# A change to a kernel

A Trainium2 kernel in raw Bass. Each change is traced through the code before it is run; then its result is given, and at the end why.

## The inputs

From the reference program:

~~~python
D_MODEL = 1024
BATCH = 1
SEQ = 1024
DEPTH = 1
DEC_BATCH = 1
DEC_SEQ = 256
PAST_LEN = 128
GRID_W = 64
BLOCK = 128
WINDOW = 128
ROPE_THETA = 10000.0
EPS = 1e-6
NEG_INF = -1e30
A_HEADS = 16
A_KV = 4
A_HD = 64
A_Q = A_HEADS * A_HD
A_KVW = A_KV * A_HD
B_HEADS = 8
B_KV = 2
B_HD = 128
B_Q = B_HEADS * B_HD
B_KVW = B_KV * B_HD
IN_COLS = A_Q + 2 * A_KVW + B_Q + 2 * B_KVW
IN_SPLITS = (A_Q, A_Q + A_KVW, A_Q + 2 * A_KVW, A_Q + 2 * A_KVW + B_Q, A_Q + 2 * A_KVW + B_Q + B_KVW)
N_BRANCH = 2
PK_HEADS = 8
N_KEYS = 128
N_EXPERTS = N_KEYS * N_KEYS
PK_DIM = 256
PK_HALF = PK_DIM // 2
PK_TOPK = 16
PEER_CHUNK = 128
kernel_name = 'hybrid_window_axial_peer_encoder'
_drawn_inputs = setup_inputs
def setup_inputs(seed: int = 0) -> dict:
    key = jax.random.key(seed)
    ks = jax.random.split(key, 20)
    f32 = jnp.float32
    D = D_MODEL
    def nrm(k, shape, scale):
        return jax.random.normal(k, shape, f32) * scale
    return {
        'x_prompt': nrm(ks[0], (BATCH, SEQ, D), 1.0),
        'x_sample': nrm(ks[1], (DEC_BATCH, DEC_SEQ, D), 1.0),
        'g_mix': 1.0 + nrm(ks[2], (DEPTH, D), 0.02),
        'w_in': nrm(ks[3], (DEPTH, D, IN_COLS), D ** -0.5),
        'w_gate': nrm(ks[4], (DEPTH, D, N_BRANCH * D), D ** -0.5),
        'b_gate': nrm(ks[5], (DEPTH, N_BRANCH * D), 0.02),
        'sink': nrm(ks[6], (DEPTH, A_HEADS), 0.5),
        'q_norm_g': 1.0 + nrm(ks[7], (DEPTH, B_HD), 0.02),
        'k_norm_g': 1.0 + nrm(ks[8], (DEPTH, B_HD), 0.02),
        'w_oa': nrm(ks[9], (DEPTH, A_Q, D), A_Q ** -0.5),
        'w_ob': nrm(ks[10], (DEPTH, B_Q, D), B_Q ** -0.5),
        'w_out': nrm(ks[11], (DEPTH, D, D), D ** -0.5),
        'g_ffn': 1.0 + nrm(ks[12], (DEPTH, D), 0.02),
        'w_query': nrm(ks[13], (DEPTH, D, PK_HEADS * PK_DIM), D ** -0.5),
        'sub_keys': nrm(ks[14], (DEPTH, PK_HEADS, 2, N_KEYS, PK_HALF), PK_HALF ** -0.5),
        'expert_u': nrm(ks[15], (DEPTH, N_EXPERTS, D), D ** -0.5),
        'expert_v': nrm(ks[16], (DEPTH, N_EXPERTS, D), PK_HEADS ** -0.5),
        'g_final': 1.0 + nrm(ks[17], (D,), 0.02),
    }
def setup_inputs(seed=0):
    import zlib
    import numpy as np
    out = dict(_drawn_inputs(seed))
    spreads = {}
    factors = {'g_mix': 4.646,
     'b_gate': 8.0,
     'sink': 8.0,
     'q_norm_g': 8.0,
     'k_norm_g': 8.0,
     'g_final': 8.251,
     'g_ffn': 8.0}
    for name, (base, spread) in spreads.items():
        noise = np.random.default_rng([zlib.crc32(name.encode()), seed]).standard_normal(out[name].shape)
        drawn = base * np.exp(spread * noise) if base else spread * noise
        out[name] = __import__('jax').numpy.asarray(drawn.astype(out[name].dtype))
    for name, factor in factors.items():
        out[name] = (out[name] * factor).astype(out[name].dtype)
    return out
~~~

## The kernel

This version passes the check below. Parts that the changes do not touch are left out, as marked.

~~~python
import concourse.bass as bass
from concourse import mybir
from contextlib import ExitStack
F32 = mybir.dt.float32
F32R = mybir.dt.float32r
I32 = mybir.dt.int32
U32 = mybir.dt.uint32
ALU = mybir.AluOpType
ACT = mybir.ActivationFunctionType
AXX = mybir.AxisListType.X
P = 128
D = 1024
KD = D // P
SAMPLE, PROMPT = 256, 1024
TOK = SAMPLE + PROMPT
NT = TOK // P
ST = SAMPLE // P
PT_ = PROMPT // P
AH, AKV, AD = 16, 4, 64
BH, BKV, BD = 8, 2, 128
A_SCALE = AD ** -0.5
B_SCALE = BD ** -0.5
QA, KA, VA, QB, KB, VB, GATE = 0, 1024, 1280, 1536, 2560, 2816, 3072
COLS = GATE + 2 * D
CW = 512
EPS = 1e-6
NEG = -1e30
ROPE_W = 2 * AD + 2 * BD
HEADS, KEYS, TOPK = 8, 128, 16
SLOTS = HEADS * TOPK
Q = 32
class Chain:
    def __init__(self, eng, sem):
        self.eng, self.sem = eng, sem
        self.base, self.i, self.per, self.n = 0, 0, 0, 0
    def __call__(self, ins):
        ins.then_inc(self.sem, 1)
        self.n += 1
        self.eng.wait_ge(self.sem, self.i * self.per + (self.base + self.n))
    def enter(self, i, per):
        self.base, self.n = self.base + self.n, 0
        self.i, self.per = i, per
    def leave(self, trips):
        assert self.n == self.per, (self.n, self.per)
        self.base += trips * self.per
        self.i, self.per, self.n = 0, 0, 0
# ... lines 47 to 51 left out
class Mem:
    def __init__(self, nc, ctx, sems, tag):
        self.nc, self.ctx, self.sems, self.tag = nc, ctx, sems, tag
    def sb(self, name, shape, dt=F32):
        return self.ctx.enter_context(self.nc.sbuf_tensor(f"{self.tag}_{name}", shape, dt))
    def ps(self, name, shape, dt=F32):
        return self.ctx.enter_context(self.nc.psum_tensor(f"{self.tag}_{name}", shape, dt))
    def sem(self, name):
        handle = self.nc.alloc_semaphore(name=f"{self.tag}_{name}")
        self.sems.append(handle)
        return handle
def release(nc, sems):
    nc.all_engine_barrier()
    nc.clear_and_free_semaphores(sems)
    nc.all_engine_barrier()
    sems.clear()
NB_ = 10
CHUNKS = COLS // CW
ORDER = (2, 3, 4, 5, 0, 1, 6, 7, 8, 9)
CHUNKS_AHEAD = 3
class Hidden:
    def __init__(self, nc, m, kept, tile, experts, g_final, x2, out, ring):
# ... lines 74 to 86 left out
        self.sum_ready, self.scaled, self.y_ready, self.stored = (m.sem(n) for n in ("sum_ready", "scaled", "y_ready", "stored"))
        self.gathered = self.weighed = 0
    def load(self, sp):
        for dst, src in zip((self.h, self.idx, self.g), self.kept):
            sp.dma_start(dst[:], src).then_inc(self.ld, 16)
    def load_last(self, sp, place):
        self.place = place
        sp.dma_start(place[:, 0, :], self.x2).then_inc(self.fin_ld, 16)
        sp.dma_start(place[:, 1, :], self.g_final.broadcast_to([P, D])).then_inc(self.fin_ld, 16)
    def store(self, sp):
        sp.wait_ge(self.y_ready, 1)
        sp.dma_start(self.out, self.place[:, 3, :]).then_inc(self.stored, 16)
        sp.wait_ge(self.stored, 16)
    def gather_upto(self, pool, slots):
        while self.gathered < slots:
            s = self.gathered
            self.gathered += 1
            if s == 0:
                pool.wait_ge(self.ld, 48)
            if s >= self.RING:
                pool.wait_ge(self.added, s - self.RING + 1)
            pool.sem_inc(self.passed, 1)
            self.nc.gpsimd.indirect_dma_start(
                out=self.ring[:, s % self.RING, :], out_offset=None, in_=self.experts,
                in_offset=bass.IndirectOffsetOnAxis(ap=self.idx[:, s:s + 1], axis=0)).then_inc(self.row_ld[s % self.RING], 16)
# ... lines 112 to 121 left out
    def add_of(self, dve, s, group):
        nc = self.nc
        if s % group == 0:
            c = slice(s, s + group)
            dve.wait_ge(self.gelued, s + group)
            nc.vector.tensor_tensor(self.w[:, c], self.ge[:, c], self.g[:, c], ALU.mult).then_inc(self.weighted, 1)
# ... lines 128 to 130 left out
        if s == 0:
            nc.vector.tensor_scalar(self.acc[:], v, w, None, ALU.mult).then_inc(self.added, 1)
        else:
            dve.wait_ge(self.added, s)
            nc.vector.scalar_tensor_tensor(self.acc[:], v, w, self.acc[:], ALU.mult, ALU.add).then_inc(self.added, 1)
    def finish(self, dve):
# ... lines 137 to 141 left out
        nc.vector.tensor_tensor_reduce(out=place[:, 3, :], in0=place[:, 2, :], in1=place[:, 2, :], scale=1.0,
                                       scalar=0.0, op0=ALU.mult, op1=ALU.add, accum_out=stat[:, 0:1]).then_inc(self.summed, 1)
# ... lines 144 to 146 left out
        nc.vector.scalar_tensor_tensor(place[:, 3, :], place[:, 2, :], stat[:, 2:3], place[:, 1, :],
                                       ALU.mult, ALU.mult).then_inc(self.y_ready, 1)
# ... lines 149 to 188 left out
def phase_norm(nc, sems, tag, nt, x, g_mix, ident_d, ident, eps, const_ld, eps_set, hT, load_weights):
    with ExitStack() as ctx:
        m = Mem(nc, ctx, sems, tag)
# ... lines 192 to 200 left out
        with nc.Block() as block:
            @block.sync
            def _(sp):
                for b in range(2):
                    sp.dma_start(xt[:, b, :], x[b * P:(b + 1) * P, :]).then_inc(x_ld[b], 16)
                sp.dma_start(grow[:], g_mix.broadcast_to([P, D])).then_inc(const_ld, 16)
                sp.dma_start(ident[:], ident_d).then_inc(const_ld, 16)
# ... lines 208 to 226 left out
            def _(dve):
                nc.vector.memset(eps[:], EPS).then_inc(eps_set, 1)
                link = Chain(dve, dve_chain)
                def square(t):
# ... lines 231 to 234 left out
                    nc.vector.tensor_tensor_reduce(out=sq[:, b, :], in0=xt[:, b, :], in1=xt[:, b, :], scale=1.0, scalar=0.0,
                                                   op0=ALU.mult, op1=ALU.add, accum_out=ss[:, b:b + 1]).then_inc(sum_ready, 1)
                def norm(t):
# ... lines 238 to 242 left out
                    nc.vector.scalar_tensor_tensor(ht[:, b, :], xt[:, b, :], rs[:, b:b + 1], grow[:],
                                                   ALU.mult, ALU.mult).then_inc(h_ready, 1)
# ... lines 245 to 251 left out
            def _(pe):
                pe.wait_ge(const_ld, 32)
                for t in range(nt):
                    pe.wait_ge(h_ready, t + 1)
                    if t >= 2:
                        pe.wait_ge(hT_ready, t - 1)
# ... lines 258 to 264 stand in the diff
        hT, w = given or (m.sb("hT", [P, KD, nt * P]), m.sb("w", [P, NL, KD, CW]))
        THERE = NL if given else 0
        ident = m.sb("ident", [P, P])
        eps = m.sb("eps", [P, 1])
        const_ld, eps_set = m.sem("const_ld"), m.sem("eps_set")
        w_ld = [m.sem(f"w_ld{b}") for b in range(NL)]
        wv = w_all.rearrange("(k p) c -> p k c", p=P)
# ... lines 272 to 274 left out
        if not given:
            phase_norm(nc, sems, tag, nt, x, g_mix, ident_d, ident, eps, const_ld, eps_set, hT,
                       lambda sp: [load_w(sp, c) for c in range(NL)])
        SG = 3
        BQK = 1280
        KRA = AKV * P
        stage = m.sb("stage", [P, SG, CW])
        kg = m.sb("kg", [P, BD])
        raw, tab = m.sb("raw", [P, RB, BQK + 256]), m.sb("tab", [P, RB, ROPE_W])
        ksq = m.sb("ksq", [P, BQK])
        kss, krt, rB = m.sb("kss", [P, NB_]), m.sb("krt", [P, NB_]), m.sb("rB", [P, nt, NB_])
# ... lines 286 to 290 left out
        mm_tile = m.sem("mm_tile")
        staged = [m.sem("staged_act"), m.sem("staged_dve")]
        stored = [m.sem(f"stored{s}") for s in range(SG)]
        kg_ld, pads_set, pads_stored = m.sem("kg_ld"), m.sem("pads_set"), m.sem("pads_stored")
        raw_ld = [m.sem(f"raw_ld{b}") for b in range(RB)]
# ... lines 296 to 302 stand in the diff
        KEY_LAG = 5 if nt > 4 else 3
        def key_tile(u, stage_of_key):
            t, off = divmod(u - (4 * nt + 1) - stage_of_key, STEP)
            return t if off == 0 and 0 <= t < nt else None
        with nc.Block() as block:
            @block.sync
            def _(sp):
                if given:
                    sp.dma_start(ident[:], ident_d).then_inc(const_ld, 32)
                if bg:
                    bg.load(sp)
                sp.dma_start(kg[:], k_norm_g.broadcast_to([P, BD])).then_inc(kg_ld, 16)
                sp.wait_ge(pads_set, 1)
                for at in (0, (nt + 1) * P):
                    sp.dma_start(kta_d[:, :, at:at + P], kT[:, 0:KRA].rearrange("p (h c) -> p h c", c=P)).then_inc(pads_stored, 16)
                for u in range(UNITS):
                    c, t = divmod(u, nt)
                    sp.wait_ge(staged[u % SIDES], u // SIDES + 1)
                    at = ORDER[c] * CW
                    sp.dma_start(proj[t * P:(t + 1) * P, at:at + CW], stage[:, u % SG, :]).then_inc(stored[u % SG], 16)
# ... lines 323 to 328 stand in the diff
                            sp.wait_ge(stored[(v * nt + k) % SG], 16 * ((v * nt + k) // SG + 1))
                        if k >= RB:
                            sp.wait_ge(kr_ready, k - RB + 1)
                        sp.dma_start(raw[:, b, 0:BQK], proj[rows, QB:VB]).then_inc(raw_ld[b], 16)
                        sp.dma_start(raw[:, b, BQK:], proj[rows, KA:VA]).then_inc(raw_ld[b], 16)
                        sp.dma_start(tab[:, b, :], rope[rows, :]).then_inc(raw_ld[b], 16)
                    if (k := key_tile(u, KEY_LAG + 1)) is not None:
                        sp.wait_ge(k_copied, 2 * (k + 1))
                        sp.dma_start(kta_d[:, :, (k + 1) * P:(k + 2) * P],
                                     kT[:, 0:KRA].rearrange("p (h c) -> p h c", c=P)).then_inc(k_stored, 16)
                        sp.dma_start(ktb_d[:, :, k * P:(k + 1) * P],
# ... lines 340 to 345 stand in the diff
                    bg.store(sp)
                for s in range(SG):
                    sp.wait_ge(stored[s], 16 * len(range(s, UNITS, SG)))
                sp.wait_ge(pads_stored, 32)
                sp.wait_ge(k_stored, 32 * nt)
                sp.wait_ge(rb_stored, 16)
            def leave(eng, copy, u, side):
                if u % SIDES == side:
                    eng.wait_ge(mm_tile, u + 1)
                    if u >= SG:
                        eng.wait_ge(stored[u % SG], 16 * (u // SG))
                    copy(stage[:, u % SG, :], acc[:, u % 4, :]).then_inc(staged[side], 1)
            @block.scalar
            def _(act):
                for u in range(UNITS):
# ... lines 361 to 364 left out
                    if (k := key_tile(u, 0)) is not None:
# ... lines 366 to 369 left out
                    if (k := key_tile(u, 1)) is not None:
                        act.wait_ge(kss_ready, k + 1)
                        if k:
                            act.wait_ge(rb_ready, k)
                        else:
                            act.wait_ge(eps_set, 1)
                        nc.scalar.activation(krt[:], kss[:], ACT.Sqrt, bias=eps[:], scale=1.0 / BD).then_inc(krt_ready, 1)
# ... lines 377 to 387 left out
            def _(dve):
# ... lines 389 to 391 left out
                nc.vector.memset(kT[:, 0:KRA], 0.0).then_inc(pads_set, 1)
                for u in range(UNITS):
# ... lines 394 to 397 left out
                    if (k := key_tile(u, 1)) is not None:
# ... lines 399 to 402 left out
                        nc.vector.reduce_sum(kss[:], ksq[:].rearrange("p (h c) -> p h c", c=BD), AXX).then_inc(kss_ready, 1)
                        link(rope_steps(nc.vector, link, ka[:], raw[:, b, BQK:], tmp[:],
                                        tab[:, b, 0:AD], tab[:, b, AD:2 * AD], AKV, 1))
                        if k >= RB:
                            dve.wait_ge(k_transposed, k - RB + 1)
                        for v in range(2):
                            nc.vector.tensor_copy(kr[:, b, 0:KRA].rearrange("p (h v c) -> p h v c", v=2, c=AD)[:, :, v, :],
                                                  ka[:].rearrange("p (h c) -> p h c", c=AD))
                    if (k := key_tile(u, 2)) is not None:
                        b = k % RB
                        dve.wait_ge(krt_ready, k + 1)
                        nc.vector.reciprocal(rB[:, k, :], krt[:]).then_inc(rb_ready, 1)
                        dve.wait_ge(rb_ready, k + 1)
                        if k == 0:
                            dve.wait_ge(kg_ld, 16)
                        keys = raw[:, b, BH * BD:BQK].rearrange("p (h c) -> p h c", c=BD)
                        kn3 = kn[:].rearrange("p (h c) -> p h c", c=BD)
                        for h in range(BKV):
                            last = nc.vector.scalar_tensor_tensor(kn3[:, h, :], keys[:, h, :], rB[:, k, BH + h:BH + h + 1], kg[:],
                                                                  ALU.mult, ALU.mult)
                        link(last)
                        rope_steps(nc.vector, link, kr[:, b, KRA:], kn[:], tmp[:],
                                   tab[:, b, 128:256], tab[:, b, 256:384], BKV, 2).then_inc(kr_ready, 1)
# ... lines 426 to 434 stand in the diff
                for u in range(UNITS):
                    c, t = divmod(u, nt)
                    if t == 0:
                        if c >= THERE:
# ... lines 439 to 445 left out
                    if (n := key_tile(u, KEY_LAG)) is not None:
# ... lines 447 to 452 left out
                        for h in range(AKV):
                            nc.tensor.transpose(tpA[:, h * P:(h + 1) * P], kr[:, b, h * P:(h + 1) * P], ident[:])
# ... lines 455 to 457 left out
def rope_steps(e, link, out, x, tmp, cos, sin, heads, sections):
    width = 64 * sections
    full = lambda ap: ap.rearrange("p (h c) -> p h c", c=width)
    e.tensor_tensor(full(out), full(x), cos.unsqueeze(1).to_broadcast([P, heads, width]), ALU.mult)
    for half in range(2):
        if sections == 1:
            cut = lambda ap, t: ap.rearrange("p (h t c) -> p h t c", t=2, c=32)[:, :, t, :]
            s = sin[:, half * 32:half * 32 + 32].unsqueeze(1).to_broadcast([P, heads, 32])
        else:
            cut = lambda ap, t: ap.rearrange("p (h s t c) -> p h s t c", s=sections, t=2, c=32)[:, :, :, t, :]
            s = sin.rearrange("p (s t c) -> p s t c", t=2, c=32)[:, :, half, :].unsqueeze(1).to_broadcast(
                [P, heads, sections, 32])
        last = e.tensor_tensor(cut(tmp, half), cut(x, 1 - half), s, ALU.mult)
    link(last)
    return e.tensor_tensor(out, out, tmp, ALU.add)
class Early:
    def __init__(self, nc, m, w):
        self.w0, self.ld, self.src = m.sb("w0", [P, KD, 512]), m.sem("ld"), w
    def load(self, sp):
        sp.dma_start(self.w0[:], self.src.rearrange("(k p) c -> p k c", p=P)[:, :, 0:512]).then_inc(self.ld, 16)
# ... lines 478 to 514 left out
def phase_attend(nc, tag, nt, proj, rope, masks, sink, q_norm_g, ident_d, state_d, mixed, bg=None, slots=0, early=None):
    sems = []
    with ExitStack() as ctx:
        m = Mem(nc, ctx, sems, tag)
        G, KEYS_B = nt, nt * P
# ... lines 520 to 523 left out
        ident, sinks, qg = m.sb("ident", [P, P]), m.sb("sinks", [P, AH]), m.sb("qg", [P, BD])
        kTA, kTB = m.sb("kTA", [P, AKV, (G + 2) * P]), m.sb("kTB", [P, BKV, KEYS_B])
        vA, vB = m.sb("vA", [P, G + 2, AKV * AD]), m.sb("vB", [P, nt, BKV * BD])
        rB = m.sb("rB", [P, nt, NB_])
        q, tab, mask = m.sb("q", [P, 2 * D]), m.sb("tab", [P, 2, ROPE_W]), m.sb("mask", [P, 2, 3 * P])
        qn, qtmp, qr = m.sb("qn", [P, D]), m.sb("qtmp", [P, D]), m.sb("qr", [P, 2 * D])
# ... lines 530 to 533 left out
        mx, nm, rsum, rinv = (m.sb(n, [P, 2, AH + BH]) for n in ("mx", "nm", "rsum", "rinv"))
        O, OT = m.sb("O", [P, 2 * D]), m.sb("OT", [P, 2 * D])
        Sa, Sb, tb, Op = m.ps("Sa", [P, 2, 512]), m.ps("Sb", [P, 1024]), m.ps("tb", [P, 2, 512]), m.ps("Op", [P, 2, 512])
        const_ld, state_ld, v_ld, pads_set = m.sem("const_ld"), m.sem("state_ld"), m.sem("v_ld"), m.sem("pads_set")
        q_ld = [m.sem(f"q_ld{b}") for b in range(2)]
        mask_ld = [m.sem(f"mask_ld{b}") for b in range(2)]
        q_ready, first_b_ready = m.sem("q_ready"), m.sem("first_b_ready")
        t_full, t_free = m.sem("t_full"), [m.sem("t_free_act"), m.sem("t_free_dve")]
        sa_full, sb_full = m.sem("sa_full"), m.sem("sb_full")
        nm_a, nm_b, prob_a_ready, prob_b_ready = m.sem("nm_a"), m.sem("nm_b"), m.sem("prob_a_ready"), m.sem("prob_b_ready")
# ... lines 544 to 550 stand in the diff
            return (i + 1, 0) if i + 1 < G else None
        def hidden(i, n):
            return slots + PER * i + n
        def source(name):
            u = fills.at(*name)
# ... lines 556 to 567 left out
        def empty(eng, copy, mine, name):
# ... lines 569 to 572 left out
            if kind == "q" and i >= 2:
                eng.wait_ge(sa_full, BH * (i - 1))
                eng.wait_ge(sb_full, BH * (i - 1))
            if kind == "a" and BH * i + name[2] // 2:
                eng.wait_ge(values_a, BH * i + name[2] // 2)
            if kind == "b" and BH * i + name[2]:
                eng.wait_ge(values_b, BH * i + name[2])
# ... lines 580 to 582 left out
        with nc.Block() as block:
            @block.sync
            def _(sp):
                def load(i):
                    b, rows = i % 2, slice(i * P, (i + 1) * P)
                    sp.dma_start(q[:, 0:D], proj[rows, QA:KA]).then_inc(q_ld[b], 16)
                    sp.dma_start(q[:, D:], proj[rows, QB:KB]).then_inc(q_ld[b], 16)
# ... lines 590 to 599 stand in the diff
                sp.dma_start(vA[:, 1:nt + 1, :], proj[:, VA:QB].rearrange("(t p) c -> p t c", p=P)).then_inc(v_ld, 16)
# ... lines 601 to 608 stand in the diff
                    if early and i == G - 4:
                        early.load(sp)
                    if i + 2 < G:
                        sp.wait_ge(q_ready, i + 2)
                        load(i + 2)
                        sp.wait_ge(nm_a, AH * (i + 1))
                        load_mask(i + 2)
                    for name in (("o", i, 1), ("o", i, 3)):
                        sp.wait_ge(t_free[fills.side(*name)], fills.done(*name))
                    sp.dma_start(mixed[i * P:(i + 1) * P, :], OT[:]).then_inc(ot_stored, 16)
                sp.wait_ge(ot_stored, 16 * G)
            @block.gpsimd
            def _(pool):
                link = Chain(pool, pool_chain)
                nc.gpsimd.memset(vA[:, 0, :], 0.0)
                nc.gpsimd.memset(vA[:, G + 1, :], 0.0)
# ... lines 625 to 631 stand in the diff
                                      tab[:, b, AD:2 * AD], AH, 1)
                def rope_b(i):
                    b = i % 2
                    three = lambda ap: ap.rearrange("p (h c) -> p h c", c=BD)
                    link(nc.gpsimd.tensor_tensor(three(qn[:]), three(q[:, D:]),
                                                 rB[:, i, 0:BH].unsqueeze(2).to_broadcast([P, BH, BD]), ALU.mult))
                    link(nc.gpsimd.tensor_tensor(three(qn[:]), three(qn[:]), qg[:].unsqueeze(1).to_broadcast([P, BH, BD]), ALU.mult))
# ... lines 639 to 645 stand in the diff
                    pool.wait_ge(state_ld, 32)
                    pool.wait_ge(v_ld, 32)
                    bg.gather_upto(pool, slots + bg.RING)
                for i in range(G):
                    if i + 1 < G:
                        link(rope_a(i + 1))
                        rope_b(i + 1)
                    if bg:
                        bg.gather_upto(pool, hidden(i, PER) + bg.RING)
            @block.scalar
            def _(act):
                def exp_a(i, g):
                    for h in (2 * g, 2 * g + 1):
                        act.wait_ge(nm_a, AH * i + h + 1)
                        nc.scalar.activation(prob_a[:, g % 2, h % 2, :], Sm[:, h % 2, :], ACT.Exp, bias=nm[:, i % 2, h:h + 1],
                                             accum_out=rsum[:, i % 2, h:h + 1]).then_inc(prob_a_ready, 1)
                def exp_b(i, g):
                    h = AH + g
                    act.wait_ge(nm_b, BH * i + g + 1)
# ... lines 665 to 692 left out
            def _(dve):
                link = Chain(dve, chain)
                def max_a(i, g):
                    dve.wait_ge(sa_full, BH * i + g + 1)
                    if BH * i + g:
                        dve.wait_ge(prob_a_ready, AH * i + 2 * g)
                    for h in (2 * g, 2 * g + 1):
# ... lines 700 to 703 left out
                        nc.vector.tensor_scalar(nm[:, i % 2, h:h + 1], mx[:, i % 2, h:h + 1], sinks[:, h:h + 1], -1.0,
                                                ALU.max, ALU.mult).then_inc(nm_a, 1)
                def max_b(i, g):
                    h = AH + g
                    dve.wait_ge(sb_full, BH * i + g + 1)
                    link(nc.vector.reduce_max(mx[:, i % 2, h:h + 1], Sb[:, 0:KEYS_B], AXX))
                    nc.vector.tensor_scalar(nm[:, i % 2, h:h + 1], mx[:, i % 2, h:h + 1], -B_SCALE, None, ALU.mult).then_inc(nm_b, 1)
                def divide(i, half):
                    for c, hs, full in ((half, slice(8 * half, 8 * half + 8), values_a),
                                        (2 + half, slice(AH + 4 * half, AH + 4 * half + 4), values_b)):
                        n = hs.stop - hs.start
                        dve.wait_ge(full, BH * i + 4 * half + 4)
# ... lines 716 to 718 left out
                        nc.vector.tensor_tensor(O[:, 512 * c:512 * c + 512].rearrange("p (h c) -> p h c", h=n),
                                                Op[:, c // 2, :].rearrange("p (h c) -> p h c", h=n),
                                                rinv[:, i % 2, hs].unsqueeze(2).to_broadcast([P, n, 512 // n]),
                                                ALU.mult).then_inc(o_free, 1)
                def move(*name):
                    empty(dve, nc.vector.tensor_copy, 1, name)
                def hide(i, place):
                    if not bg:
                        return
                    four, stage, n = place // 8 * 4, place // 4 % 2, place % 4
                    if stage == 0:
                        bg.dot_of(dve, hidden(i, four + n))
# ... lines 731 to 745 stand in the diff
                max_a(0, 0)
                max_b(0, 0)
                for i in range(G):
                    for g in range(BH):
# ... lines 750 to 772 left out
            def _(pe):
# ... lines 774 to 785 left out
                def queries(i, c):
                    if c == 0:
                        pe.wait_ge(q_ready, i + 1)
# ... lines 789 to 792 left out
                def scores_a(i, g):
                    if g % 4 == 0:
                        moved("q", i, g // 4)
                    if BH * i + g:
                        pe.wait_ge(nm_a, AH * i + 2 * g)
# ... lines 798 to 802 left out
                def scores_b(i, g):
                    if g % 4 == 0:
                        moved("q", i, 2 + g // 4)
                    if BH * i + g:
                        pe.wait_ge(prob_b_ready, BH * i + g)
# ... lines 808 to 812 left out
                def spread_a(i, g):
                    for s in range(2):
                        pe.wait_ge(prob_a_ready, AH * i + 2 * g + s + 1)
                        turn(("a", i, 2 * g + s), prob_a[:, g % 2, s, 0:3 * P])
                def spread_b(i, g):
                    pe.wait_ge(prob_b_ready, BH * i + g + 1)
                    for c in range(BANKS):
                        turn(("b", i, g, c), prob_b[:, 512 * c:512 * c + min(512, KEYS_B - 512 * c)])
                def values_of_a(i, g):
                    for h in (2 * g, 2 * g + 1):
                        moved("a", i, h)
                        if h % 8 == 0 and BH * i + g:
                            pe.wait_ge(o_free, 4 * i + 2 * (h // 8) - 1)
                        for t in range(3):
                            last = nc.tensor.matmul(Op[:, 0, h % 8 * AD:h % 8 * AD + AD], pT_a[:, h % 2, t * P:(t + 1) * P],
                                                    vA[:, i + t, h // 4 * AD:h // 4 * AD + AD], start=(t == 0), stop=(t == 2))
                    last.then_inc(values_a, 1)
                def values_of_b(i, g):
                    for c in range(BANKS):
                        moved("b", i, g, c)
                    if g % 4 == 0 and BH * i + g:
                        pe.wait_ge(o_free, 4 * i + 2 * (g // 4))
                    for t in range(nt):
                        last = nc.tensor.matmul(Op[:, 1, g % 4 * BD:g % 4 * BD + BD], pT_b[:, t * P:(t + 1) * P],
# ... lines 837 to 843 stand in the diff
                scores_a(0, 0)
                scores_b(0, 0)
                pe.wait_ge(v_ld, 32)
                pe.wait_ge(pads_set, 1)
                for i in range(G):
                    for g in range(BH):
                        then = after(i, g)
                        if then:
                            scores_a(*then)
                        spread_b(i, g)
                        if then:
# ... lines 855 to 862 left out
    release(nc, sems)
def phase_merge(nc, tag, G, x, mixed, proj, b_gate, w_oa, w_ob, w_out, ident_d, x2, bg=None, first=0, early=None):
    sems = []
    with ExitStack() as ctx:
        m = Mem(nc, ctx, sems, tag)
        ident = m.sb("ident", [P, P])
# ... lines 869 to 896 left out
        with nc.Block() as block:
            @block.sync
            def _(sp):
# ... lines 900 to 903 left out
                def load_gate(i):
                    sp.dma_start(gate[:, i % 2, :], proj[rows(i), GATE:]).then_inc(gate_ld[i % 2], 16)
# ... lines 906 to 910 left out
                for h in range(2):
                    for br, (dst, src) in enumerate(((wa, w_oa), (wb, w_ob))):
                        cols = slice(h * 512, h * 512 + 512)
                        if h + br:
                            sp.dma_start(dst[h][:], src.rearrange("(k p) c -> p k c", p=P)[:, :, cols]).then_inc(w_ld[h][br], 16)
                        if (h, br) == (0, 1):
                            load_gate(0)
                            sp.dma_start(bias[:], b_gate.broadcast_to([P, 2 * D])).then_inc(bias_ld, 16)
                sp.dma_start(ident[:], ident_d).then_inc(ident_ld, 16)
# ... lines 920 to 983 left out
            def _(dve):
# ... lines 985 to 987 left out
                def gates(i, h):
                    cols = slice(h * 512, h * 512 + 512)
                    for br in range(2):
# ... lines 991 to 994 left out
                        nc.vector.tensor_tensor(part[:, br, :], Y[:, br, cols],
                                                gate[:, i % 2, br * D + h * 512:br * D + h * 512 + 512],
                                                ALU.mult).then_inc(y_free, 1)
# ... lines 998 to 1047 left out
    release(nc, sems)
def phase_query(nc, tag, x2, g_ffn, w_query, sub_keys, ident_d, iota_d, kept, x_next, g_mix, first_ds, hT_next, w_first):
    sems = []
    with ExitStack() as ctx:
        m = Mem(nc, ctx, sems, tag)
        B = ST
        assert B == 2 and PT_ == HEADS
        ident, iota, gffn, gmix = m.sb("ident", [P, P]), m.sb("iota", [P, TOPK]), m.sb("gffn", [P, D]), m.sb("gmix", [P, D])
# ... lines 1056 to 1078 left out
        q_full, q_ready, s_full, s_free = m.sem("q_full"), m.sem("q_ready"), m.sem("s_full"), m.sem("s_free")
# ... lines 1080 to 1082 left out
        with nc.Block() as block:
            @block.sync
            def _(sp):
# ... lines 1086 to 1091 left out
                sp.dma_start(gffn[:], g_ffn.broadcast_to([P, D])).then_inc(gain_ld, 16)
                sp.dma_start(ident[:], ident_d).then_inc(ident_ld, 16)
# ... lines 1094 to 1283 left out
def phase_experts(nc, sems, tag, nt, x2, g_ffn, w_query, sub_keys, experts, g_final, ident_d, iota_d, fold_d, unfold_d, out, kept=None):
    with ExitStack() as ctx:
# ... lines 1286 to 1290 left out
        ident = m.sb("ident", [P, P])
# ... lines 1292 to 1337 left out
        q_ready = m.sem("q_ready")
# ... lines 1339 to 1376 left out
        with nc.Block() as block:
# ... lines 1378 to 1524 left out
            def _(dve):
                link = Chain(dve, chain)
                def norm(n):
                    dve.wait_ge(root, n(1))
                    link(nc.vector.reciprocal(stat[:, 2:3], stat[:, 1:2]))
                    nc.vector.scalar_tensor_tensor(h_next[:, which(n), :], source(n)[:], stat[:, 2:3], gffn[:], ALU.mult, ALU.mult).then_inc(h_ready, 1)
                def top16(lists):
                    def top8(eight, scores):
# ... lines 1533 to 1535 left out
                        dve.sem_inc(dve_passed, 1)
# ... lines 1537 to 1543 left out
                    dve.sem_inc(dve_passed, 1)
                    link(top8(slice(8, 16), 1))
                def choose(n, heads, part):
                    if part == 0:
                        dve.wait_ge(s_full, mul(n, HEADS, heads[-1] + 1))
                        dve.sem_inc(dve_passed, 1)
                        top16([(top[:, h, p, :], topi[:, h, p, :], sc[:, h % 2, p * P:(p + 1) * P], rest[:, h % 2, p, :])
                               for h in heads for p in range(2)])
                    elif part == 1:
                        dve.sem_inc(s_free, len(heads))
# ... lines 1554 to 1559 left out
                        dve.sem_inc(dve_passed, 1)
# ... lines 1561 to 1588 left out
                def choose_all(n, heads):
                    for part in range(3):
                        choose(n, heads, part)
                    dve.sem_inc(heads_chosen, len(heads))
# ... lines 1593 to 1602 left out
                def soften(n):
                    dve.sem_inc(chosen, 1)
# ... lines 1605 to 1607 left out
                def first(n):
                    if n.base == 0:
                        dve.sem_inc(used, BACK)
                        dve.sem_inc(s_free, 2)
                        dve.sem_inc(y_ready, 1)
# ... lines 1613 to 1623 left out
                    if kept and n.base:
                        dve.wait_ge(g_stored, 16 * n.base)
                        dve.sem_inc(dve_passed, 1)
                    gates(n)
                    if kept:
                        dve.sem_inc(kept_ready, 1)
                def tile(n, more, before):
# ... lines 1631 to 1638 left out
                    for g in range(STEPS + 1):
                        if g >= 1:
                            dve.wait_ge(gelued, mul(n, STEPS, g))
                            c = slice(PAIR * (g - 1), PAIR * g)
                            nc.vector.tensor_tensor(wgt[:, c], ge[:, c], g_now[:, c], ALU.mult).then_inc(weighted, 1)
                        if g < STEPS:
                            for s in range(PAIR * g, PAIR * (g + 1)):
# ... lines 1646 to 1648 left out
                                nc.vector.tensor_tensor_reduce(
                                    out=junk[:, s % 2, :], in0=ring[:, s % RING, 0:D], in1=h_now[:], scale=1.0, scalar=0.0,
                                    op0=ALU.mult, op1=ALU.add, accum_out=dot[:, s:s + 1]).then_inc(dotted, 1)
                        if not before:
                            if g == 0:
                                gates_some(GROUPS[0], g_now, 1)
                            for part in range(3):
                                if (h := own_at(g, part)) is not None:
                                    choose(n, (h,), part)
                                    if part == 2:
                                        dve.sem_inc(heads_chosen, 1)
                                    if part == 2 and h == HEADS - 1:
                                        dve.sem_inc(chosen, 1)
# ... lines 1662 to 1683 left out
                def norm_y(count, stored):
                    dve.wait_ge(root2, count)
                    link(nc.vector.reciprocal(stat[:, 5:6], stat[:, 4:5]))
                    dve.wait_ge(out_stored, stored)
                    nc.vector.scalar_tensor_tensor(yo[:], y, stat[:, 5:6], gfin[:], ALU.mult, ALU.mult).then_inc(yo_ready, 1)
# ... lines 1689 to 1694 left out
            def _(pe):
# ... lines 1696 to 1700 left out
                def query(n, h, p):
                    if p == 0:
                        if h == 0:
                            pe.wait_ge(hT_ready, n(1))
                        pe.wait_ge(q_ready, mul(n, HEADS, h + 1))
# ... lines 1706 to 1710 left out
                def scores(n, h, place):
                    pe.wait_ge(q_ready, mul(n, HEADS, h + 1 + 2))
# ... lines 1713 to 1731 left out
                def tile(n, more, before):
                    nxt = At(n.i, 1, n.base + 1)
                    for g in range(STEPS + 1):
                        if g >= 1:
                            pe.wait_ge(diag_ready, mul(n, STEPS, g))
                            pe.sem_inc(pe_passed, 1)
# ... lines 1738 to 1748 left out
                        if more:
# ... lines 1750 to 1755 left out
                            if (h := head_at(g, 4, before)) is not None:
# ... lines 1757 to 1760 left out
                    pe.sem_inc(pe_passed, 1)
# ... lines 1762 to 1767 left out
def build(nc, x, g_mix, w_all, b_gate, sink, q_norm_g, k_norm_g, w_oa, w_ob, w_out, g_ffn, w_query,
          sub_keys, experts, g_final, rope, masks, ident, iota, fold, unfold, out):
    def scratch(name, shape, dt=F32):
        return nc.dram_tensor(name, shape, dt, kind="Internal").ap()
    proj, mixed, x2 = scratch("proj_dram", (TOK, COLS)), scratch("mixed_dram", (TOK, 2 * D)), scratch("x2_dram", (TOK, D))
    kept = [scratch("kept_h_dram", (TOK, D)), scratch("kept_idx_dram", (TOK, SLOTS), I32), scratch("kept_g_dram", (TOK, SLOTS))]
    def parts(prompt):
# ... lines 1775 to 1781 stand in the diff
        phase_attend(nc, tag + "_att", nt, proj_, rope_, masks_, sink, q_norm_g, ident, state, mixed_, *hidden)
    def merge(part, *hidden):
        tag, nt, state, (x_, proj_, mixed_, x2_, out_, rope_, masks_), kept_ = part
        phase_merge(nc, tag + "_mrg", nt, x_, mixed_, proj_, b_gate, w_oa, w_ob, w_out, ident, x2_, *hidden)
# ... lines 1786 to 1792 stand in the diff
        rows = slice(t0 * P, (t0 + G) * P)
        sems = []
        phase_experts(nc, sems, f"{tag}_exp{t0}", G, x2_[rows, :], g_ffn, w_query, sub_keys, experts, g_final, ident, iota,
                      fold, unfold, out_[rows, :], [ap[rows, :] for ap in kept_] if keep else None)
        if keep:
            release(nc, sems)
    class Hiding:
        def __init__(self, part, tile, ring):
            self.part, self.tile, self.ring, self.ctx, self.sems = part, tile, ring, ExitStack(), []
        def __enter__(self):
            tag, nt, state, (x_, proj_, mixed_, x2_, out_, rope_, masks_), kept_ = self.part
            return Hidden(nc, Mem(nc, self.ctx, self.sems, f"{tag}_hid{self.tile}"), kept_, self.tile, experts, g_final, x2_, out_,
                          self.ring)
        def __exit__(self, *failed):
            self.ctx.close()
            release(nc, self.sems)
    sample, prompt = parts(False), parts(True)
    project(sample, None, None)
    attend(sample)
    merge(sample)
    sems = []
    with ExitStack() as normed:
        m = Mem(nc, normed, sems, "normed")
        given = m.sb("hT", [P, KD, PT_ * P]), m.sb("w", [P, CHUNKS_AHEAD, KD, CW])
# ... lines 1817 to 1823 stand in the diff
            early = Early(nc, Mem(nc, front, sems, "early"), w_oa)
            attend(prompt, hidden, 0, early)
            merge(prompt, hidden, SLOTS // 2, early)
        release(nc, sems)
    mix(prompt, 0, PT_, False)
def kernel(x_prompt, x_sample, g_mix, w_in, w_gate, b_gate, sink, q_norm_g, k_norm_g, w_oa, w_ob, w_out,
# ... lines 1830 to 1838 left out
    cos_a, sin_a = rope_tables(pos, AD)
    cos_r, sin_r = rope_tables(pos // 64, BD // 2)
    cos_c, sin_c = rope_tables(pos % 64, BD // 2)
    rope = np.concatenate([cos_a, sin_a, cos_r, cos_c, sin_r, sin_c], -1).astype(np.float32)
# ... lines 1843 to 1874 left out
~~~

## The check

Each version is built for the chip and then run in the instruction-level simulator with its race detector on. The run must end, and the outputs must be finite and agree with the reference within bounds. A version can fail by a data race, a semaphore race, a deadlock, NaN or inf, wrong values, a read of memory that it has not written, or a refusal by the build. The simulator fills memory that was never written with NaN and refuses most reads of bytes that still belong to an earlier tile. The race detector takes semaphore waits and drains, with what follows from them, as order. Queue order serves between TensorE's matmuls and transposes, except in the row-tile case below; on another engine it does not order a compute instruction's write after an earlier compute instruction's read, whatever the distance. It also counts as data races, when nothing orders them, two engines on one PSUM bank and 32-partition quadrant, reads included; two matmuls from different row tiles of one tiling mode into one bank and quadrant; and two Pool instructions in which different Q7 cores both read or both write the same 16 partitions, the cores being counted from each operand's start partition. A wait on an engine's compute instruction covers its earlier compute instructions. Most reads of SBUF or PSUM bytes last written under another tensor's name are refused, padding included.

## Change 1, to the kernel above

~~~diff
--- before.py
+++ after.py
@@ -258,7 +258,7 @@
                     for k in range(KD):
                         last = nc.tensor.transpose(tp[:, t % 2, k * P:(k + 1) * P], ht[:, t % 2, k * P:(k + 1) * P], ident[:])
                     last.then_inc(h_transposed, 1)
-def phase_project(nc, sems, tag, nt, x, g_mix, w_all, ident_d, proj, rope, k_norm_g, state_d, given=None, bg=None):
+def phase_project(nc, sems, tag, nt, x, g_mix, w_all, ident_d, proj, rope, k_norm_g, q_norm_g, state_d, given=None, bg=None):
     with ExitStack() as ctx:
         m = Mem(nc, ctx, sems, tag)
         NL, RB, SIDES = (CHUNKS_AHEAD, 1, 1) if bg else (6, 2, 2)
@@ -296,7 +296,12 @@
         ksq_ready, kss_ready, krt_ready, rb_ready = (m.sem(n) for n in ("ksq_ready", "kss_ready", "krt_ready", "rb_ready"))
         kr_ready, k_transposed, k_copied, k_stored = (m.sem(n) for n in ("kr_ready", "k_transposed", "k_copied", "k_stored"))
         rb_stored, links = m.sem("rb_stored"), m.sem("links")
-        kta_d, ktb_d, rb_d = state_d
+        kta_d, ktb_d, rb_d, q0_d = state_d
+        if q0_d is not None:
+            q0, qr0, qt0 = m.sb("q0", [P, 2 * D]), m.sb("qr0", [P, 2 * D]), m.sb("qt0", [P, D])
+            qn0 = q0[:, D:]
+            tab0, qg0 = m.sb("tab0", [P, ROPE_W]), m.sb("qg0", [P, BD])
+            q0_ld, q0_ready, q0_stored, q0_chain = (m.sem(n) for n in ("q0_ld", "q0_ready", "q0_stored", "q0_chain"))
         UNITS = CHUNKS * nt
         plan = Plan(0, SLOTS, UNITS, 1, 1)
         STEP = 5 if nt > 4 else 3
@@ -323,6 +328,12 @@
                     if t == 0 and c and c - 1 + NL < CHUNKS:
                         sp.wait_ge(mm_tile, c * nt)
                         load_w(sp, c - 1 + NL)
+                    if q0_d is not None and u == 6 * nt:
+                        for v in (1, 2, 4, 5):
+                            sp.wait_ge(stored[v * nt % SG], 16 * (v * nt // SG + 1))
+                        for dst, src in ((q0[:, 0:D], proj[0:P, QA:KA]), (q0[:, D:], proj[0:P, QB:KB]), (tab0[:], rope[0:P, :]),
+                                         (qg0[:], q_norm_g.broadcast_to([P, BD]))):
+                            sp.dma_start(dst, src).then_inc(q0_ld, 16)
                     if (k := key_tile(u, -1)) is not None:
                         b, rows = k % RB, slice(k * P, (k + 1) * P)
                         for v in range(4):
@@ -340,6 +351,10 @@
                                      kT[:, KRA:].rearrange("p (h c) -> p h c", c=P)).then_inc(k_stored, 16)
                 sp.wait_ge(rb_ready, nt)
                 sp.dma_start(rb_d, rB[:]).then_inc(rb_stored, 16)
+                if q0_d is not None:
+                    sp.wait_ge(q0_ready, 1)
+                    sp.dma_start(q0_d, qr0[:]).then_inc(q0_stored, 16)
+                    sp.wait_ge(q0_stored, 16)
                 if bg:
                     sp.wait_ge(mm_tile, nt * (CHUNKS - 1))
                     bg.load_last(sp, w[:, (CHUNKS - 2) % NL, :, :].rearrange("p (a k) c -> p a (k c)", k=KD // 4))
@@ -426,9 +441,25 @@
                         dve.wait_ge(kr_ready, k + 1)
                 if bg:
                     bg.finish(dve)
+            def first_queries(pool):
+                link = Chain(pool, q0_chain)
+                three = lambda ap: ap.rearrange("p (h c) -> p h c", c=BD)
+                bg.gather_upto(pool, 90)
+                pool.wait_ge(q0_ld, 64)
+                pool.wait_ge(rb_ready, 1)
+                link(rope_steps(nc.gpsimd, link, qr0[:, 0:D], q0[:, 0:D], qt0[:], tab0[:, 0:AD], tab0[:, AD:2 * AD], AH, 1))
+                bg.gather_upto(pool, 96)
+                link(nc.gpsimd.tensor_tensor(three(qn0), three(q0[:, D:]),
+                                             rB[:, 0, 0:BH].unsqueeze(2).to_broadcast([P, BH, BD]), ALU.mult))
+                link(nc.gpsimd.tensor_tensor(three(qn0), three(qn0), qg0[:].unsqueeze(1).to_broadcast([P, BH, BD]), ALU.mult))
+                bg.gather_upto(pool, 100)
+                rope_steps(nc.gpsimd, link, qr0[:, D:], qn0, qt0[:], tab0[:, 128:256], tab0[:, 256:384],
+                           BH, 2).then_inc(q0_ready, 1)
             if bg:
                 @block.gpsimd
                 def _(pool):
+                    if q0_d is not None:
+                        first_queries(pool)
                     bg.gather_upto(pool, SLOTS)
             @block.tensor
             def _(pe):
@@ -544,7 +575,9 @@
         values_a, values_b = m.sem("values_a"), m.sem("values_b")
         o_free, ot_stored = m.sem("o_free"), m.sem("ot_stored")
         pool_chain, chain = m.sem("pool_chain"), m.sem("chain")
-        kta_d, ktb_d, rb_d = state_d
+        kta_d, ktb_d, rb_d, q0_d = state_d
+        turned = 0 if q0_d is None else 1
+        q0_ld = m.sem("q0_ld")
         def after(i, g):
             if g + 1 < BH:
                 return i, g + 1
@@ -590,10 +623,13 @@
                     sp.dma_start(tab[:, b, :], rope[rows, :]).then_inc(q_ld[b], 16)
                 def load_mask(i):
                     sp.dma_start(mask[:, i % 2, :], masks[i * P:(i + 1) * P, :]).then_inc(mask_ld[i % 2], 16)
-                load(0)
+                if turned:
+                    sp.dma_start(qr[:], q0_d).then_inc(q0_ld, 16)
+                else:
+                    load(0)
                 load_mask(0)
-                for dst, src in ((rB[:], rb_d), (qg[:], q_norm_g.broadcast_to([P, BD])), (ident[:], ident_d),
-                                 (sinks[:], sink.broadcast_to([P, AH]))):
+                for dst, src in ((ident[:], ident_d), (sinks[:], sink.broadcast_to([P, AH])),
+                                 (rB[:], rb_d), (qg[:], q_norm_g.broadcast_to([P, BD]))):
                     sp.dma_start(dst, src).then_inc(const_ld, 16)
                 sp.dma_start(kTA[:], kta_d).then_inc(state_ld, 16)
                 sp.dma_start(kTB[:], ktb_d).then_inc(state_ld, 16)
@@ -601,8 +637,9 @@
                 sp.dma_start(vB[:], proj[:, VB:GATE].rearrange("(t p) c -> p t c", p=P)).then_inc(v_ld, 16)
                 if bg:
                     bg.load(sp)
-                sp.wait_ge(q_ready, 1)
-                sp.wait_ge(first_b_ready, 1)
+                if not turned:
+                    sp.wait_ge(q_ready, 1)
+                    sp.wait_ge(first_b_ready, 1)
                 load(1)
                 load_mask(1)
                 for i in range(G):
@@ -625,7 +662,7 @@
                 pool.sem_inc(pads_set, 1)
                 def rope_a(i):
                     b = i % 2
-                    pool.wait_ge(q_ld[b], 48 * (i // 2 + 1))
+                    pool.wait_ge(q_ld[b], 48 * (i // 2 + (1 if b else 1 - turned)))
                     if i:
                         pool.wait_ge(t_full, fills.at("q", i - 1, 3) + 1)
                     return rope_steps(nc.gpsimd, link, qr[:, 0:D], q[:, 0:D], qtmp[:], tab[:, b, 0:AD],
@@ -639,7 +676,10 @@
                     rope_steps(nc.gpsimd, link, qr[:, D:], qn[:], qtmp[:], tab[:, b, 128:256], tab[:, b, 256:384],
                                BH, 2).then_inc(q_ready, 1)
                     pool.wait_ge(q_ready, i + 1)
-                rope_a(0).then_inc(q_ready, 1)
+                if turned:
+                    pool.sem_inc(q_ready, 1)
+                else:
+                    rope_a(0).then_inc(q_ready, 1)
                 pool.wait_ge(q_ready, 1)
                 pool.wait_ge(const_ld, 64)
                 if bg:
@@ -731,15 +771,18 @@
                     else:
                         bg.add_of(dve, hidden(i, four + n), 4)
                 dve.wait_ge(const_ld, 64)
-                dve.wait_ge(q_ld[0], 48)
-                three = lambda ap: ap.rearrange("p (h c) -> p h c", c=BD)
-                normed = O[:, 0:D]
-                link(nc.vector.tensor_tensor(three(normed), three(q[:, D:]),
-                                             rB[:, 0, 0:BH].unsqueeze(2).to_broadcast([P, BH, BD]), ALU.mult))
-                link(nc.vector.tensor_tensor(three(normed), three(normed), qg[:].unsqueeze(1).to_broadcast([P, BH, BD]), ALU.mult))
-                rope_steps(nc.vector, link, qr[:, D:], normed, O[:, D:2 * D], tab[:, 0, 128:256], tab[:, 0, 256:384],
-                           BH, 2).then_inc(first_b_ready, 1)
-                dve.wait_ge(first_b_ready, 1)
+                def first_b():
+                    dve.wait_ge(q_ld[0], 48)
+                    three = lambda ap: ap.rearrange("p (h c) -> p h c", c=BD)
+                    normed = O[:, 0:D]
+                    link(nc.vector.tensor_tensor(three(normed), three(q[:, D:]),
+                                                 rB[:, 0, 0:BH].unsqueeze(2).to_broadcast([P, BH, BD]), ALU.mult))
+                    link(nc.vector.tensor_tensor(three(normed), three(normed), qg[:].unsqueeze(1).to_broadcast([P, BH, BD]), ALU.mult))
+                    rope_steps(nc.vector, link, qr[:, D:], normed, O[:, D:2 * D], tab[:, 0, 128:256], tab[:, 0, 256:384],
+                               BH, 2).then_inc(first_b_ready, 1)
+                    dve.wait_ge(first_b_ready, 1)
+                if not turned:
+                    first_b()
                 for c in range(4):
                     move("q", 0, c)
                 dve.wait_ge(mask_ld[0], 16)
@@ -837,7 +880,10 @@
                                                 vB[:, t, g // 4 * BD:g // 4 * BD + BD], start=(t == 0), stop=(t == nt - 1))
                     last.then_inc(values_b, 1)
                 pe.wait_ge(const_ld, 64)
-                pe.wait_ge(first_b_ready, 1)
+                if turned:
+                    pe.wait_ge(q0_ld, 16)
+                else:
+                    pe.wait_ge(first_b_ready, 1)
                 for c in range(4):
                     queries(0, c)
                 pe.wait_ge(state_ld, 32)
@@ -1775,7 +1821,7 @@
         rows = slice(SAMPLE, TOK) if prompt else slice(0, SAMPLE)
         tag, nt = ("prompt", PT_) if prompt else ("sample", ST)
         state = (scratch(tag + "_kta_dram", (P, AKV, (nt + 2) * P)), scratch(tag + "_ktb_dram", (P, BKV, nt * P)),
-                 scratch(tag + "_rb_dram", (P, nt, NB_)))
+                 scratch(tag + "_rb_dram", (P, nt, NB_)), scratch("first_queries_dram", (P, 2 * D)) if prompt else None)
         return tag, nt, state, [ap[rows, :] for ap in (x, proj, mixed, x2, out, rope, masks)], [ap[rows, :] for ap in kept]
     def attend(part, *hidden):
         tag, nt, state, (x_, proj_, mixed_, x2_, out_, rope_, masks_), kept_ = part
@@ -1786,7 +1832,7 @@
     def project(part, given, bg):
         tag, nt, state, (x_, proj_, mixed_, x2_, out_, rope_, masks_), kept_ = part
         sems = []
-        phase_project(nc, sems, tag + "_proj", nt, x_, g_mix, w_all, ident, proj_, rope_, k_norm_g, state, given, bg)
+        phase_project(nc, sems, tag + "_proj", nt, x_, g_mix, w_all, ident, proj_, rope_, k_norm_g, q_norm_g, state, given, bg)
         release(nc, sems)
     def mix(part, t0, G, keep):
         tag, nt, state, (x_, proj_, mixed_, x2_, out_, rope_, masks_), kept_ = part
@@ -1817,7 +1863,7 @@
         first_chunks = [w_all.rearrange("(k p) c -> p k c", p=P)[:, :, c * CW:(c + 1) * CW] for c in ORDER[:CHUNKS_AHEAD]]
         phase_query(nc, "sample_qry", sample[3][3], g_ffn, w_query, sub_keys, ident, iota, sample[4], prompt[3][0], g_mix,
                     first_chunks, *given)
-        with Hiding(sample, 0, 8) as hidden:
+        with Hiding(sample, 0, 7) as hidden:
             project(prompt, given, hidden)
     with Hiding(sample, 1, 5) as hidden:
         with ExitStack() as front:
~~~

### Trace

1. Hunks in order.
 - `phase_project` gains `q_norm_g`.
 - `state_d` gains `q0_d`. New SBUF tensors `q0`, `qr0` (8192 bytes each), `qt0` (4096), `tab0` (1536), `qg0` (512). New semaphores `q0_ld`, `q0_ready`, `q0_stored`, `q0_chain`.
 - SP at `u == 6 * nt` waits on `stored` and issues four loads.
 - SP tail stores `qr0` to `q0_d`.
 - Pool runs `first_queries` with gathers between its steps.
 - `phase_attend` unpacks four, adds `turned` and `q0_ld`, replaces `load(0)` by a load of `qr`, reorders the constant loads and drops two SP waits.
 - `rope_a` has a new `q_ld` count; `rope_a(0)` becomes `pool.sem_inc(q_ready, 1)`.
 - DVE `first_b` is conditional; PE waits on `q0_ld`.
 - `parts` makes `first_queries_dram` for the prompt; the first ring goes from 8 to 7.

2. Do the DRAM reads at u = 48 (nt = 8) see finished stores? `ORDER = (2, 3, 4, 5, 0, 1, ...)`: QA (columns 0 to 1023) is positions 4 and 5; QB (1536 to 2559) is column chunks 3 and 4, positions 1 and 2. So `(1, 2, 4, 5)` is the right set. Tile 0 of each is unit 8, 16, 32, 40.
 - v=1: `stored[2]` >= 48, units 2, 5, 8.
 - v=2: `stored[1]` >= 96, six stores ending at 16.
 - v=4: `stored[2]` >= 176, eleven ending at 32.
 - v=5: `stored[1]` >= 224, fourteen ending at 40.

 The Trainium skill's DMA page warns that two DMAs in flight on one semaphore can satisfy a wait early. Here `leave` waits `stored[u % SG] >= 16 * (u // SG)` before refilling the slot, so one store per slot is in flight. Later stores touch other rows or columns. The reads are ordered.

3. Are the loads complete when Pool reads? Four DMAs add 16 each; the only wait is `pool.wait_ge(q0_ld, 64)`, the full total. The partial-count hazard does not arise. `rB[:, 0, 0:BH]` is written by the reciprocal of k = 0 with `rb_ready`, and `pool.wait_ge(rb_ready, 1)` covers it; later DVE writes go to `rB[:, k, :]`, disjoint bytes.

4. Pool arithmetic. The GPSIMD page says consecutive Pool instructions are no barrier between cores. `rope_steps` writes `qr0[:, 0:D]` and both halves of `qt0`, then links the last one before the add reads them; a wait on an engine's compute instruction covers its earlier compute instructions. The add is linked outside (q0_chain 2), the two multiplies give 3 and 4, and the second `rope_steps` links at 5. Reuse of `qt0` therefore follows a wait on its reader. `qn0` aliases `q0[:, D:]`: input and output of the first multiply are the same elements, an exact in-place elementwise operation. All operands start at partition 0, are fp32 and lie in SBUF; none is in PSUM. The gathers in between write ring rows only and do not touch `q0_chain`.

5. Does the query result match the old one? The old formula is q times rB times qg, then rope with columns 128:256 and 256:384 over BH heads, 2 sections; the A half uses columns 0:64 and 64:128 over AH heads, 1 section. The new calls use the same slices. Both halves of `qr0` are written, so the store reads no unwritten byte.

6. Can the blocked Pool stall the phase? `gather_upto(pool, 90)` needs no `q0_ld`; its last trip, s = 89, waits `added >= 83`. DVE handles 128 slots over 80 units, about 1.6 each, so unit 48 needs about slot 78, below 90. SP at u = 48 needs `kr_ready` up to 3 (k = 3 load at u = 47), which DVE gives at u = 45, and copied keys for k = 0 and 1. None needs slot 90. After q0_ld, gathers to 96 and 100 need `added` 90 and 94, then the rest follow. SP's tail waits `q0_ready` before `load_last`; Pool does not need `load_last`, and only `bg.finish` does. No cycle.

7. Does ring 7 break the lead of dots over adds? Gather s waits `added >= s - 6`. The prompt's project dot and add placement is left out, so its group size cannot be checked. The attend phase groups by four with ring 5, showing neither a multiple of 128 nor a ring of 8 is required there. A small doubt stays.

8. Space. Known parts: hT 32768, w 49152, stage 6144, raw 6144, ksq 5120, new 22528, and a ring whose width is unprinted; if rows hold both expert vectors, seven are 57344, sum 179200. The other Hidden buffers and key buffers are partly left out. A rough guess for them brings about 206000 to 210500 against about 212800 bytes usable. The total cannot be formed exactly; the reduced ring gives 8192 back under that width. The risk remains but no overflow is shown.

9. Does DRAM hand over correctly? `sp.wait_ge(q0_ready, 1)`, the store, then `sp.wait_ge(q0_stored, 16)` and the barriers of `release` precede `phase_attend`. `qr` is filled whole there, 2 * D columns, and PE waits `q0_ld >= 16`, one DMA's full count.

10. `q_ld` counts with turned = 1. i=1: `48 * (0 + 1)` = 48 from load(1). i=2: `48 * (1 + 0)` = 48, and load(2) is now the first on `q_ld[0]`. i=3: 96. i=6: 144, loads 2, 4, 6. i=7: 192, loads 1, 3, 5, 7. For the sample, turned = 0 keeps the old values.

11. With the two SP waits gone, may load(1) overwrite `q`? No load(0) is issued and `first_b` is not traced, so nobody reads `q` before. load(2) waits `q_ready >= 2`, the end of `rope_b(1)`, the last reader of tile 1. `tab` alternates.

12. `q_ready`: the Pool increment gives 1, `rope_b(1)` gives 2. Could PE's wait for 1 be met by the other? `rope_a(1)` waits `t_full` past ("q", 0, 3), which PE posts after its wait. SP's wait for 2 precedes load(2), which `rope_a(2)` needs before the next increment. The same `t_full` wait orders Pool's write of `qr` behind PE's reads and, through PE's `q0_ld` wait, behind the DMA.

13. `first_b_ready` is skipped in all three printed waiters: SP, DVE and PE. ACT's lines are partly left out; no printed one waits there. Reordering `const_ld` loads is harmless, as every printed wait asks for 64. `O` was only scratch in `first_b`; `divide` writes it before its own use. For the sample `q0_d` is None and every new branch is off; the unused semaphore stays at 0.

14. Weighing: no fault found. The riskiest new access is PE's read of the DMA-filled `qr` followed by Pool's overwrite, closed by `pe.wait_ge(q0_ld, 16)` and the `t_full` wait in `rope_a`. Residual doubts are the SBUF total and the unprinted group size under ring 7. The forecast is a pass.

Verdict before the run: it passes the check (chance of passing: 84 in 100).

### Result

The version failed with a data race.

~~~text
RaceCondition: Single-core race (core 0)
READ(prompt_att_vA) without proper synchronization with prior op WRITE(prompt_att_vA) which is Pool instruction #179, but this READ is only synchronized with Pool instructions through #178.
Prior Instruction I-6792 :  PL Memset out=[dt.float32@prompt_att_vA_set:[[2560, 128], [1, 256]]] mode=Const constant=0 
Current Instruction I-10201 :  PE Matmult wait:S[prompt_att_t_free_act]>=4 out=[dt.float32@prompt_att_Op_set:[[1024, 128], [1, 64]]] in=[dt.float32@prompt_att_vA_set:[[2560, 128], [1, 64]], dt.float32@prompt_att_pT_a_set:[[768, 128], [1, 128]]] start_tensor_calc=True stop_tensor_calc=False tile_size=(128, 128) tile_position=(0, 0) 
~~~

## Trying a fix

The message pairs a PE matmul into `Op` that reads `vA` (I-10201) with the Pool memset I-6792, Pool instruction #179; the read is ordered only through #178. With `start_tensor_calc=True` the slice is `t == 0`, likely the front pad `vA[:, 0, :]`. `pool.sem_inc(pads_set, 1)` is a bare sequencer increment, so PE's `pads_set` wait does not prove that the memsets finished. Before the change, `rope_a(0).then_inc(q_ready, 1)`, a later Pool instruction, covered both memsets when `queries(0, 0)` waited on `q_ready`. The change's `pool.sem_inc(q_ready, 1)` removed that cover. A repair can tie `pads_set` to the completion of the second memset, which also covers the first. The bare `q_ready` increment may stay: no Pool data stands behind it, and `q0_ld` guards `qr`.

~~~diff
--- before.py
+++ after.py
@@ -659,6 +659,5 @@
                 link = Chain(pool, pool_chain)
                 nc.gpsimd.memset(vA[:, 0, :], 0.0)
-                nc.gpsimd.memset(vA[:, G + 1, :], 0.0)
-                pool.sem_inc(pads_set, 1)
+                nc.gpsimd.memset(vA[:, G + 1, :], 0.0).then_inc(pads_set, 1)
                 def rope_a(i):
                     b = i % 2
~~~

PE already waits for `pads_set` at 1 before any values matmul. That increment now comes with completion of the last memset, so both pads are ordered before PE's reads in both attend phases. The count stays one and no space is added; the memsets depend on nothing later, so no cycle arises. The remaining risk is a second fault later in the prompt's attend phase, perhaps in left-out lines that leaned on the old `q_ready` or `first_b_ready`. The printed waits show none. Chance of passing: 88 in 100.

The patched version passed the check.

The run confirms that PE lacked an order behind the front pad's memset, which the second memset's completion also covers, and no further fault showed; the patched version was not run on a chip. The patch cures the fault, which only the prompt's attend phase had: in the sample's, `rope_a(0)` with its attached increment still covered the memsets. It takes back no part of the change, and Pool itself waits for nothing more. Giving each memset its own increment would also serve, with PE's wait raised to 2.

## Why change 1 failed

The Trainium skill's PSUM page states the rule: an increment on a sequencer instruction such as a nop does not by itself signal that earlier engine instructions completed; one on a drain does. The reported matmul has `t == 0`, so it reads `vA[:, i, ...]` with i below G, and of the two pads that can only be the front one, at i = 0. The back pad is first read at i = G - 1, after PE's wait for `q_ready` at 2, which the attached increment in `rope_b(1)` gives.

On a chip the same missing order is a real hazard. The memsets start early and PE first waits for DMAs, so stale pads would probably be rare (not run).

The trace in hindsight. Step 12 stopped short, though what it says of the counts holds. It treated "The Pool increment gives 1" purely as a count and asked only whether another increment could meet the wait. It did not ask which completed work stood behind value 1 before and after.

No step visited `vA`, its memsets or `pads_set`, although the memsets, the bare `pool.sem_inc(pads_set, 1)`, `pe.wait_ge(pads_set, 1)` and the `vA[:, i + t, ...]` read are all printed.

Step 14's "no fault found" falls with this. Step 6 also miscounts: with ring 7, gathers up to 96 and 100 end at s = 95 and 99 and need `added` 89 and 93, not 90 and 94. Its conclusion does not depend on those numbers, and the patched version passed.

To carry over. When a change replaces a completion increment attached to an engine instruction by a bare `sem_inc`, list every earlier read and write on that engine whose completion the waiters of that semaphore relied on. Check that each is still ordered before them, for example by a wait on an increment attached to it, to a later engine instruction of that engine, or to a drain.
